# A change to a kernel

A Trainium2 kernel in raw Bass. Each change is traced through the code before it is run; then its result is given, and at the end why.

## The inputs

From the reference program:

~~~python
D_MODEL = 1024
BATCH = 1
SEQ = 256
DEPTH = 2
MEM_LEN = 256
HEAD_DIM = 64
SELF_WIDTH = 3 * D_MODEL // 4
N_MOBA_HEADS = SELF_WIDTH // HEAD_DIM
N_DIFF_HEADS = SELF_WIDTH // (2 * HEAD_DIM)
N_MEM_HEADS = 4
MEM_WIDTH = N_MEM_HEADS * HEAD_DIM
A_IN = 3 * SELF_WIDTH + MEM_WIDTH
B_IN = SELF_WIDTH + MEM_WIDTH
D_FF = 4 * D_MODEL
MOBA_BLOCK = 256
MOBA_TOPK = 3
Q_BLOCK = 128
MOBA_Q_CHUNK = 32
ROPE_THETA = 10000.0
EPS = 1e-6
NEG = -1e30
N_A_LAYERS = DEPTH // 2
N_B_LAYERS = DEPTH - N_A_LAYERS
DEPTH_2 = 1
CHUNK = 64
MIX_WIDTH = D_MODEL
A_WIDTH = MIX_WIDTH // 2
B_WIDTH = MIX_WIDTH - A_WIDTH
A_HEADS = A_WIDTH // HEAD_DIM
B_HEADS = B_WIDTH // HEAD_DIM
KV_LATENT = 128
IDX_HEADS = 4
IDX_DIM = 32
TOPK_MAX = 256
NUM_BUCKETS = 32
MAX_DISTANCE = 128
ROPE_BASE = 10000.0
RMS_EPS = 1e-6
GN_EPS = 1e-5
FFN_HIDDEN = ((-(-(8 * D_MODEL) // 3) + 255) // 256) * 256
IN_WIDTH = sum(IN_SIZES)
IN_OFFSETS = [int(o) for o in np.cumsum(IN_SIZES)[:-1]]
def setup_inputs(seed=0):
    out = dict(first_inputs(seed))
    for name, value in second_inputs(seed + 1).items():
        if name != "x":
            out[name + "_2"] = value
    return out
def setup_inputs(seed=0):
    import zlib
    import numpy as np
    out = dict(_drawn_inputs(seed))
    spreads = {}
    factors = {'a_lambda': 3.282,
     'a_mem_norm': 8.0,
     'kv_norm': 4.868,
     'b_norm_attn': 8.0,
     'b_mem_norm': 8.0,
     'q_norm_w_2': 8.0,
     'k_norm_w_2': 8.0,
     'kv_norm_w_2': 6.984,
     'rel_bias_2': 5.981,
     'ret_gn_w_2': 7.887,
     'ret_gn_b_2': 6.938,
     'norm2_w_2': 4.229}
    for name, (base, spread) in spreads.items():
        noise = np.random.default_rng([zlib.crc32(name.encode()), seed]).standard_normal(out[name].shape)
        drawn = base * np.exp(spread * noise) if base else spread * noise
        out[name] = __import__('jax').numpy.asarray(drawn.astype(out[name].dtype))
    for name, factor in factors.items():
        out[name] = (out[name] * factor).astype(out[name].dtype)
    return out
~~~

## The kernel

This version passes the check below. Parts that the changes do not touch are left out, as marked.

~~~python
from contextlib import ExitStack
import math
import numpy as np
import concourse.bass as bass
from concourse import mybir
F32 = mybir.dt.float32
F32R = mybir.dt.float32r
BF16 = mybir.dt.bfloat16
ACT = mybir.ActivationFunctionType
ALU = mybir.AluOpType
AX_X = mybir.AxisListType.X
P = 128
TOK = 256
NT = TOK // P
D = 1024
KT = D // P
DH = 64
COLS = 512
UK = 4
RING = 4
FRING = 3
AHEAD = 3
SELF = 768
DFF = 4096
CHUNKS = DFF // COLS
FFN = 2816
FCHUNK = 256
FCHUNKS = FFN // FCHUNK
EPS = 1e-6
GN_EPS = 1e-5
NEG = -1e30
BELOW = -3.0e38
TAKEN = -3.4e38
TOPK = 64
CONSTS = 16 * 12
STATS = 340
Q_QB, Q_KA, Q_IK, Q_C = 16, 20, 21, 22
MAX8 = 8
LAM_INIT = 0.8 - 0.6 * math.exp(-0.3 * 0)
SCALE = DH ** -0.5
IDX_SCALE = 32 ** -0.5
IDX_W_SCALE = 4 ** -0.5
SMALL = 292
GAINS = ["a_mem_norm", "b_mem_norm", "a_norm_attn", "a_norm_mlp", "kv_norm", "b_norm_attn",
         "b_norm_mlp", "norm1_w_2", "final_norm", "norm2_w_2"]
FIRST = 3
def shape_tables():
    half = DH // 2
# ... lines 49 to 69 left out
def build(nc, A, out):
    UNITS = []
    def unit(w, rows, cols, nk=UK):
        n = sum(c for _, c in cols)
        view = lambda r, k, c0, c: w[r:r + P * k, c0:c0 + c].rearrange("(k p) n -> p k n", p=P)
        if len(cols) == 1:
            h = nk // 2
            parts = [(view(rows + P * h * i, h, cols[0][0], n), slice(h * i, h * i + h), slice(0, n))
                     for i in range(2)]
        else:
            at, parts = 0, []
            for c0, c in cols:
                parts.append((view(rows, nk, c0, c), slice(0, nk), slice(at, at + c)))
                at += c
        un = Step()
# ... lines 85 to 87 left out
    def chunk_units(w, cols):
        return [unit(w, h * UK * P, cols) for h in range(2)]
    STEPS = []
# ... lines 91 to 95 left out
    def add(kind):
        st = Step()
        st.kind = kind
        STEPS.append(st)
        return st
    ctx = ExitStack()
    with ctx:
        def sb(name, shape, dt=F32):
            return ctx.enter_context(nc.sbuf_tensor(name, shape, dt))
        def sem(name):
            return ctx.enter_context(nc.semaphore(name))
        raw = sb("raw", [P, RING, UK * COLS])
        whi = sb("whi", [P, RING, UK * COLS], F32R)
        wlo = sb("wlo", [P, RING, UK * COLS], F32R)
        x = sb("x", [P, NT, D])
        set_hi = [sb(f"set{i}_hi", [P, KT, TOK], F32R) for i in range(2)]
        set_lo = [sb(f"set{i}_lo", [P, KT, TOK], F32R) for i in range(2)]
        o_nat = sb("o_nat", [P, NT, D])
        zq = sb("zq", [P, 2, NT, COLS])
        rt = sb("rope_tmp", [P, 2, COLS])
        qk = sb("qk", [P, 24, TOK])
        v = sb("v", [P, NT, SELF])
        e = sb("e", [P, 2, COLS])
        wT = sb("wT", [P, 2, COLS])
        memkv = sb("memkv", [P, 2, COLS])
        rope1 = sb("rope1_sb", [P, NT, 4 * 32])
        rope2 = sb("rope2_sb", [P, NT, 4 * 32])
# ... lines 123 to 129 left out
        kvn = sb("kvn", [P, P])
        qkn = sb("qkn", [P, 2, DH])
        wukv = sb("wukv", [P, 2, DH])
        dec = sb("dec", [P, NT, 16])
        selmask = sb("selmask", [P, NT, TOK], BF16)
        stat = sb("stat", [P, STATS])
        newton = sb("newton", [P, 2, 16])
        minus_half = sb("minus_half", [P, 16])
        junk1 = sb("junk1", [P, P], BF16)
        rel8 = sb("rel8", [32, 8])
        mem_nat = o_nat
        hidden = zq[:, 0, :, :]
        zs = o_nat[:, 0, 0:2 * SMALL].rearrange("p (t n) -> p t n", t=2)
        sn = o_nat[:, 1, 0:768].rearrange("p (t b n) -> p t b n", t=2, b=3)
        relu_dots = wT[:, :, :].rearrange("p a b -> p (a b)").rearrange("p (h n) -> p h n", h=4)
        score = [o_nat[:, 0, SMALL + 4:SMALL + 4 + P], e[:, 1, COLS - TOK:COLS]]
        work = wT[:, 1, COLS - TOK:COLS]
        btoep = [memkv[:, :, :].rearrange("p a b -> p (a b)").rearrange("p (h n) -> p h n", h=4),
                 set_lo[1][:, 0:4, :].bitcast(F32)]
        fgb = qk[:, 16:20, :].rearrange("p a b -> p (a b)")
        gn = zq[:, 0, :, :]
        query_sq = zq[:, 1, :, :]
        junk = wT[:, :, :].rearrange("p a b -> p (a b)").bitcast(BF16).rearrange("p (t n) -> p t n", t=NT)
        lamrow = rt[:, 0, 0:256].rearrange("p (a b d) -> p a b d", a=2, b=2)
        lamprod = rt[:, 0, 256:384].rearrange("p (a d) -> p a d", a=2)
        onehot = e[0:32, 0, :]
        biasvec = e[0:8, 1, :]
        grow = [qk[0:len(group) * KT, 23 - i, 0:P] for i, group in enumerate((GAINS[:FIRST], GAINS[FIRST:]))]
        headq = qk[:, 0:16, :].rearrange("p (b c) n -> p b c n", c=2)
        ncol = [0]
        def col(n):
            ncol[0] += n
            assert ncol[0] <= STATS, ncol
            return stat[:, ncol[0] - n:ncol[0]]
        pb = lambda n: ctx.enter_context(nc.psum_tensor(n, [P, COLS], F32))
        Pb = [pb(f"proj{i}") for i in range(2)]
        Tb = [pb(f"turn{i}") for i in range(2)]
        Sb = [pb(f"score{i}") for i in range(2)]
        Ob = [pb(f"outp{i}") for i in range(2)]
        for i in range(2):
            for b in "PTSO":
                free[b, i] = None
        landed = [sem(f"unit_landed{i}") for i in range(RING)]
        hi_done = sem("hi_done")
        lo_done = sem("lo_done")
        mul_done = sem("mul_done")
        t_full = sem("t_full")
        t_hi = sem("t_hi")
        t_evac = [sem(f"t_evac{i}") for i in range(2)]
        chunk_evac = sem("chunk_evac")
        rope_done = sem("rope_done")
        s_full = sem("s_full")
        nmax_done = sem("nmax_done")
        exp_done = sem("exp_done")
        w_done = sem("w_done")
        o_full = sem("o_full")
        osq_done = sem("osq_done")
        o_evac = sem("o_evac")
        resid_done = sem("resid_done")
        ss_done = sem("ss_done")
        rstd_done = sem("rstd_done")
        relu_done = sem("relu_done")
        relu2_done = sem("relu2_done")
        silu_done = sem("silu_done")
        dots_done = sem("dots_done")
        dots_used = sem("dots_used")
        sel_done = sem("sel_done")
        kava_done = sem("kava_done")
        ka_done = sem("ka_done")
        sn_done = sem("sn_done")
        qn_done = sem("qn_done")
        qsq_done = sem("qsq_done")
        decayed = sem("decayed")
        yc_done = sem("yc_done")
        ysq_done = sem("ysq_done")
        yn_done = sem("yn_done")
        ob_done = sem("ob_done")
        sum_done = sem("sum_done")
        inverse_done = sem("inverse_done")
        x_normed = sem("x_normed")
        dve_chain = sem("dve_chain")
        pool_chain = sem("pool_chain")
        heads_zeroed = sem("heads_zeroed")
        consts_made = sem("consts_made")
        mem_landed = [sem(f"mem_landed{i}") for i in range(2)]
        x_landed, consts_landed = sem("x_landed"), sem("consts_landed")
        gain_cols = sem("gain_cols")
        lam_sum, lam_exp, lam_done = sem("lam_sum"), sem("lam_exp"), sem("lam_done")
        gains_landed, gn_landed = [sem(f"gains_landed{i}") for i in range(2)], sem("gn_landed")
        bias_vec, bias_stored = sem("bias_vec"), sem("bias_stored")
        late_landed = sem("late_landed")
        bias_landed = sem("bias_landed")
        stored = sem("stored")
        bias_dram = nc.dram_tensor("bias_by_distance", (8, 512), F32, kind="Internal").ap()
        def turned(n):
            return t_evac[n % 2], n // 2 + 1
        def t_use():
            n = count.t
            count.t += 1
            return n
        def turn_operand(src, half, gains, ready, set_free, cols=None):
            st = add("turn_operand")
            st.src, st.half, st.gains, st.ready, st.set_free = src, half, gains, ready, set_free
            st.use, st.hi = [t_use(), t_use()], count.hi
            count.hi += 2
            return st.use
        split_next = [0]
        def split(u):
            while split_next[0] <= u:
                st = add("split")
                st.u = split_next[0]
                split_next[0] += 1
        def multiply(u, lhs, k0, use, bank, start, stop, hold=False, tiles=range(NT)):
            st = add("multiply")
            st.u, st.lhs, st.k0, st.use, st.bank, st.start = u, lhs, k0, use, bank, start
            st.stop, st.freed, st.tiles = stop, [free[bank, t] for t in range(NT)] if start else None, tiles
            if not hold:
                split(u + AHEAD)
        def multiply_around(action, *a):
            multiply(*a, hold=True, tiles=[0])
            done = action()
            multiply(*a, hold=True, tiles=[1])
            return done
        def half_around(action, us, h, lhs, use, bank="P"):
            done = multiply_around(action, us[h], lhs, UK * h, use, bank, h == 0, h == 1)
            split(us[h] + AHEAD)
            return done
        def evacuate(u, pieces, scale, slot_free=None, silu=False, bank="P"):
            st = add("evacuate")
            st.u, st.pieces, st.scale, st.chunk = u, pieces, scale, count.chunk
            st.slot_free, st.silu, st.bank = slot_free, silu, bank
            for t in range(NT):
                free[bank, t] = (chunk_evac, 2 * count.chunk + t + 1)
            count.chunk += 1
            return st
        def rope(slot, n, table):
            st = add("rope")
            st.slot, st.n, st.table, st.chunk, st.rope = slot, n, table, count.chunk, count.rope
            count.rope += 1
            return st
        def turn_heads(src, blocks, pieces, ready):
            st = add("turn_heads")
            st.src, st.blocks, st.pieces, st.ready = src, blocks, pieces, ready
            st.use = [t_use(), t_use()]
            return st.use
        LOW, HIGH, ALL = slice(0, DH), slice(DH, P), slice(0, P)
        tok = lambda t: slice(t * P, (t + 1) * P)
        def pairs(a, first, n):
            return [(ALL, slice(a, a + n), lambda t: qk[:, first:first + n, tok(t)])]
        def heads(a, first, n):
            return [(LOW, slice(a, a + n), lambda t: headq[LOW, first:first + n, 0, tok(t)]),
                    (HIGH, slice(a, a + n), lambda t: headq[HIGH, first:first + n, 1, tok(t)])]
        def s_use(release):
            n = count.s
            count.s += 1
            f = free["S", n % 2]
            free["S", n % 2] = release
            return n, f
        def o_use():
            n = count.o
            count.o += 1
            f = free["O", n % 2]
            free["O", n % 2] = (o_evac, n + 1)
            return n, f
        ITEMS = []
# ... lines 295 to 311 left out
        def mix(it):
            count.w += 1
            it.w = count.w
            st = add("mix")
            st.it = it
        def turn_weights(it):
            it.use = t_use()
            st = add("turn_weights")
            st.it = it
        def attend(it, vneed):
            it.o, it.o_free = o_use()
            it.vneed = vneed
            if it.kind == "diff":
                count.osq += 1
                it.osq = count.osq
            st = add("attend")
            st.it = it
            return it.o + 1
        def norm(pair):
            st = add("diff_norm")
            st.items, (st.oss, st.ors) = pair, pair[0].both
        def residual(half, bank, u, scale):
            st = add("residual")
            st.half, st.bank, st.u, st.scale, st.r = half, bank, u, scale, count.resid
            count.resid += 2
            for t in range(NT):
                free[bank, t] = (resid_done, st.r + t + 1)
            return st
        def statistics(src, ready, factor=None, kind="plain"):
            st = add("statistics")
            st.src, st.ready, st.n, st.ss, st.rs = src, ready, count.rstd, col(2), col(2)
            st.what, st.factor = kind, factor
            if kind == "final":
                st.ss2, st.r2 = col(2), col(2)
            st.sums = count.ss
            count.ss += 2 if kind == "final" else 1
            count.rstd += 2 if kind == "final" else 1
            st.n_done = count.rstd
            return st
# ... lines 351 to 360 left out
        qk2 = chunk_units(w, [(512, 256), (SELF + 512, 256)])
        def out_units(w, rows=(0, 512)):
            return [unit(w, r, [(c, COLS)]) for r in rows for c in (0, COLS)]
        def mul_chunk_half(us, h, lhs, uses, bank="P", mixed=()):
            multiply(us[h], lhs, UK * h, uses[h], bank, h == 0, h == 1, hold=True)
            for it in mixed:
                mix(it)
            split(us[h] + AHEAD)
        def turn_mem(name, h, free):
            return turn_operand(mem_nat, h, [(g_at(name), 1, UK * h)], (mem_landed[h], 16), free)[-1]
        def turn_x(h, name, s):
            return turn_operand(x, h, [(g_at(name), s, UK * h)], (x_landed, 16), None)[-1]
# ... lines 373 to 377 left out
        x1 = [half_around(lambda: turn_x(0, "a_norm_attn", 0), memA, 1, 1, m1[1])]
        def mem_pieces(slot):
            return [((0, 256), lambda t: zq[:, slot, t, 0:256]),
                    ((256, 512), lambda t: memkv[:, 1, t * 256:t * 256 + 256])]
        mk = memkv[:, 0, :].rearrange("p (b n) -> p b n", b=2)
        mem_keys = [(ALL, slice(0, 2), lambda t: mk[:, :, tok(t)])]
        def chunk_ready(ch):
            return lambda t: (chunk_evac, 2 * ch + t + 1)
        def rope_ready(r):
            return lambda t: (rope_done, 2 * r + t + 1)
# ... lines 388 to 406 left out
        def mem_item(p, t, qneed, kneed):
            return scores("mem", p, t, 6 + p, mk[:, p, :], max(qneed, kneed))
        def diff_item(h, t):
            return scores("diff", h, t, h, qk[:, 16 + h, :], h_use[h // 2])
        h_use = [turn_heads(zq[:, 1], [0, 1, 2, 3], qk_pieces(0), rope_ready(r0.rope))[-1]]
        zfree[1] = h_use[0] + 1
        multiply(v0[0], 0, 0, x1[0], "P", True, False, hold=True, tiles=[0])
# ... lines 414 to 416 left out
        multiply(v0[0], 0, 0, x1[0], "P", True, False, hold=True, tiles=[1])
# ... lines 418 to 446 left out
        def mul_mem(h, t):
            multiply(memB[h], 1, UK * h, mB[h], "P", h == 0, h == 1, hold=True, tiles=[t])
# ... lines 449 to 477 left out
            def last_items():
                done = around()
                attend(items[2], vneed)
                o_all = attend(items[3], vneed)
                if items[0].kind == "diff":
                    norm(items[2:4])
                return o_all, done
# ... lines 485 to 489 left out
        def out_tail(u, third, fourth, xset, gain):
            multiply(*third, "P", False, True, hold=True)
            r = residual(0, "P", third[0], None)
            split(u + AHEAD)
            a = multiply_around(lambda: turn_operand(x, 0, [(gain, xset, 0)], (resid_done, r.r + 2), 0)[-1],
                                *fourth, "S", False, True)
            r = residual(1, "S", fourth[0], None)
            split(third[0] + AHEAD)
            return a, r
        def memory_keys():
            return turn_heads(zq[:, 1], [0, 1], mem_keys, chunk_ready(memB_chunk))[-1]
# ... lines 501 to 503 left out
        def mlp_units(w_up, w_down):
            base = len(UNITS)
            up = lambda j: [unit(w_up, h * UK * P, [(j * COLS, COLS)]) for h in range(2)]
            down = lambda j: [unit(w_down, j * COLS, [(c * COLS, COLS)]) for c in range(2)]
            up(0)
            for j in range(CHUNKS - 1):
                up(j + 1)
                down(j)
            down(CHUNKS - 1)
            return base
# ... lines 514 to 533 left out
        def mlp_end(base, gain, scale):
            ul = base + 4 * CHUNKS - 2
            mlp_step = STEPS[-1]
            uset, xset = mlp_step.uset, mlp_step.hset
            multiply(ul, uset, 0, count.t - 1, "S", False, True, hold=True)
            r0 = residual(0, "S", ul, scale)
            split(ul + AHEAD)
            hidden_use = count.t - 1
            a = multiply_around(lambda: turn_operand(x, 0, [(gain, xset, 0)], (resid_done, r0.r + 2), 0)[-1],
                                ul + 1, uset, 0, hidden_use, "O", False, True)
            return a, residual(1, "O", ul + 1, scale), ul + 1
# ... lines 545 to 581 left out
        def causal_item(p, t):
            return scores("causal", p, t, p, qk[:, 16 + p, :], k_use if p < 4 else k2_use)
# ... lines 584 to 610 left out
        st = add("late_loads")
        st.o = count.o
# ... lines 613 to 615 left out
        at = 512 + SMALL
# ... lines 617 to 636 left out
        INDEX_BLOCK = [8, 10, 9, 11]
        index_q = lambda h: (lambda t: qk[32 * h:32 * h + 32, INDEX_BLOCK[h]:INDEX_BLOCK[h] + 1, tok(t)])
        def turn_small():
            return turn_heads(sn[:, :, :, :].rearrange("p t b n -> p t (b n)"), [0, 1, 2],
                              [(slice(32 * h, 32 * h + 32), slice(0, 1), index_q(h)) for h in range(4)] +
                              pairs(1, Q_IK, 2), lambda t: (sn_done, t + 1))[-1]
# ... lines 643 to 645 left out
        def index_scores(t):
            n = P * (t + 1)
            per = COLS // n
            st = add("index_scores")
            st.t, st.n, st.per, st.use, st.banks, st.dots = t, n, per, sn_use, [], count.dots
            st.m8, st.ind = col(8), col(4)
            for b in range(4 // per):
                count.dots += 1
                st.banks.append(s_use((dots_done, count.dots)))
            return st
        def retention_scores(p, after):
            st = add("retention_scores")
            st.p, st.use, st.banks, st.after = p, max(kb_use, qb_use), [], after
            for a in range(2):
                count.decayed += 1
                st.banks.append(s_use((decayed, count.decayed)))
        def retention_out(p):
            st = add("retention_out")
            st.p, st.need = p, vr_need
            st.o, st.o_free = o_use()
            return o_full, st.o + 1
        def idx_item(p, t):
            return scores("idx", p, t, p, qk[:, Q_KA, :], max(ka_use, qa_use))
        def select(ix, first, last):
            st = add("select")
            st.st, st.rounds = ix, (first, last)
        def step(kind, of):
            add(kind).st = of
        def tile(us, h, t, use):
            multiply(us[h], 0, UK * h, use[h], "P", h == 0, h == 1, hold=True, tiles=[t])
# ... lines 676 to 678 left out
        kava.use, kava.s, kava.ss, kava.rs = sn_use, s_use((kava_done, 1)), col(2), col(2)
# ... lines 680 to 728 left out
        st = add("gain_load")
        st.free = zfree[0]
# ... lines 731 to 746 left out
        multiply(ua, 1, UK, o2, "P", True, False, hold=True, tiles=[0])
# ... lines 748 to 750 left out
        multiply(ua, 1, UK, o2, "P", True, False, hold=True, tiles=[1])
# ... lines 752 to 764 left out
        def unit_gate(j, h):
            n = 2 * FCHUNK
            parts = [(A[nm][0][h * UK * P:(h + 1) * UK * P, j * FCHUNK:(j + 1) * FCHUNK]
                      .rearrange("(k p) n -> p k n", p=P), slice(0, UK), slice(i * FCHUNK, (i + 1) * FCHUNK))
                     for i, nm in enumerate(("w_gate_2", "w_up_2"))]
            un = Step()
            un.n, un.nk, un.parts = n, UK, parts
            UNITS.append(un)
            return len(UNITS) - 1
        def unit_fdown(j):
            return unit(A["w_down_2"][0], j * FCHUNK, [(0, D)], nk=2)
# ... lines 776 to 787 left out
        st = add("ffn")
        st.base, st.uset, st.hset, st.t0, st.hi0 = fbase, 1, 0, count.t, count.hi
        st.relu0, st.rs = count.relu2, rs_f
        st.freed = {b: [free[b, t] for t in range(NT)] for b in "PSO"}
        st = add("store")
        st.u, st.rs, st.r = len(UNITS) - 1, rs_f, count.resid
        N_UNITS = len(UNITS)
        slot, prev, fills = [], [], []
# ... lines 796 to 803 left out
        assert fbase % RING == 0
        def shaped(buf, u):
            un = UNITS[u]
            return buf[:, slot[u], 0:un.nk * un.n].rearrange("p (k n) -> p k n", k=un.nk)
# ... lines 808 to 810 left out
        def _(sp):
            def load(u):
                if prev[u] is not None:
                    sp.wait_ge(hi_done, prev[u] + 1)
                    sp.wait_ge(lo_done, prev[u] + 1)
                dst = shaped(raw, u)
                for src, ks, cs in UNITS[u].parts:
                    sp.dma_start(dst[:, ks, cs], src).then_inc(landed[slot[u]], 16)
            def load_mlp(base, w_up, w_down):
                with sp.Fori(0, CHUNKS - 1) as j:
                    for c in range(4):
# ... lines 822 to 825 left out
                        for i in range(2):
# ... lines 827 to 831 left out
                            sp.dma_start(dst[:, 2 * i:2 * i + 2, :], src.rearrange("(k p) n -> p k n", p=P))\
                              .then_inc(landed[slot[u]], 16)
            def load_ffn(base):
                with sp.Fori(1, FCHUNKS - 2) as j:
                    for c in range(3):
# ... lines 837 to 840 left out
                        for i in range(2):
# ... lines 842 to 845 left out
                            else:
                                src = A["w_down_2"][0][bass.ds(j * FCHUNK + i * P, P), :]
                                d_ = dst[:, i:i + 1, :]
                            sp.dma_start(d_, src.rearrange("(k p) n -> p k n", p=P)).then_inc(landed[slot[u]], 16)
            def load_gains(group):
                names = (GAINS[:FIRST], GAINS[FIRST:])[group]
                for i, g in enumerate(names):
                    g_ap = A[g] if len(A[g].shape) == 1 else A[g][0]
                    sp.dma_start(grow[group][i * KT:(i + 1) * KT, :], g_ap.rearrange("(k p) -> k p", p=P))\
                      .then_inc(gains_landed[group], 16)
            def load_constants():
                load_gains(1)
                def spread(dst, src):
                    sp.dma_start(dst, src.partition_broadcast(P)).then_inc(consts_landed, 16)
# ... lines 860 to 872 left out
            def load_memory(h):
                cols = slice(h * COLS, (h + 1) * COLS)
                sp.dma_start(mem_nat[:, :, cols], A["mem"][0][:, cols].rearrange("(t p) n -> p t n", p=P))\
                  .then_inc(mem_landed[h], 16)
# ... lines 877 to 904 left out
            def behind(ins):
                chain[0] += 1
                ins.then_inc(pool_chain, 1)
                pool.wait_ge(pool_chain, chain[0])
            def inverse_rms(dst, ss, n, eps=EPS):
                width = dst.shape[1]
                var, r2 = newton[:, 0, 0:width], newton[:, 1, 0:width]
                behind(pool.tensor_scalar(var, ss, 1.0 / n, eps, ALU.mult, ALU.add))
                behind(pool.tensor_tensor(dst, var, minus_half[:, 0:width], ALU.pow))
                behind(pool.tensor_tensor(r2, dst, dst, ALU.mult))
                behind(pool.tensor_tensor(r2, r2, var, ALU.mult))
                behind(pool.tensor_scalar(r2, r2, -0.5, 1.5, ALU.mult, ALU.add))
                return pool.tensor_tensor(dst, dst, r2, ALU.mult)
            sums = [0]
            def inverse_of_sums(dst, ss, n, eps=EPS):
                sums[0] += 1
                pool.wait_ge(sum_done, sums[0])
                inverse_rms(dst, ss, n, eps).then_inc(inverse_done, 1)
# ... lines 923 to 1000 left out
        def _(act):
            def split_hi(u):
                if u >= N_UNITS:
                    return
                act.wait_ge(landed[slot[u]], 32 * fills[u])
                if prev[u] is not None:
                    act.wait_ge(mul_done, 2 * prev[u] + 2)
                act.activation(shaped(whi, u), shaped(raw, u), ACT.Copy).then_inc(hi_done, 1)
            def split_hi_loop(u, j, j0, per):
                act.wait_ge(landed[slot[u]], j * 32 + (32 * fills[u] - 32 * j0))
                act.wait_ge(mul_done, j * (2 * per) + (2 * prev[u] + 2 - 2 * per * j0))
                act.activation(shaped(whi, u), shaped(raw, u), ACT.Copy).then_inc(hi_done, 1)
            def mlp_chunk(st, j, peel, last=False):
                u0 = st.base + 2 + AHEAD + (4 * peel)
                one = (lambda u: split_hi(u)) if isinstance(j, int) else (lambda u: split_hi_loop(u, j, peel, 4))
                one(u0)
                hidden_hi(st, j, UK, 2)
                one(u0 + 1)
                relu(j * 8 + (2 * st.base + 6))
                one(u0 + 2)
                if last:
                    hidden_hi(st, j + 1, 0, 2)
                one(u0 + 3)
            def relu(multiplied, bank=Pb):
                for t in range(NT):
                    act.wait_ge(mul_done, multiplied + (t + 1))
                    act.activation(hidden[:, t, :], bank[t][:], ACT.Relu).then_inc(relu_done, 1)
            def ffn_chunk(st, j, peel):
                u0 = st.base + 2 + AHEAD + 3 * peel
                one = (lambda u: split_hi(u)) if isinstance(j, int) else (lambda u: split_hi_loop(u, j, peel, 3))
                one(u0)
                hidden_hi(st, j, 0, 1)
                one(u0 + 1)
                silu(st, j * 6 + (2 * st.base + 6))
                one(u0 + 2)
            def hidden_hi(st, j, k0, per):
                for b in range(2):
                    act.wait_ge(t_full, j * 2 + (st.t0 + b + 1))
                    k = k0 + per * b
                    act.activation(set_hi[st.uset][:, k:k + per, :], Tb[(st.t0 + b) % 2][:, 0:per * TOK], ACT.Copy)\
                       .then_inc(t_hi, 1)
            def silu(st, multiplied, bank=Pb):
                for t in range(NT):
                    act.wait_ge(mul_done, multiplied + (t + 1))
                    act.activation(zq[:, 1, t, 0:FCHUNK], bank[t][:, 0:FCHUNK], ACT.Silu, scale=st.rs.rs[:, t:t + 1])\
                       .then_inc(silu_done, 1)
            def biases(h):
                return bass.AP(bias_dram.tensor, h * 512, [[1, P], [512, 4], [1, TOK]])
            banks = {"P": Pb, "S": Sb, "O": Ob}
            for st in STEPS:
# ... lines 1051 to 1069 left out
                elif st.kind == "turn_operand":
                    for b in range(2):
                        n = st.use[b]
                        act.wait_ge(t_full, n + 1)
                        if st.set_free and b == 0:
                            act.wait_ge(mul_done, st.set_free)
                        for g, s, k0 in st.gains:
                            k = k0 + 2 * b
                            if g is None:
                                ins = act.activation(set_hi[s][:, k:k + 2, :], Tb[n % 2][:], ACT.Copy)
                            else:
                                kk = 4 * st.half + 2 * b
                                act.wait_ge(gain_cols, 1 if g < FIRST * KT else 3)
                                for i in range(2):
                                    ins = act.activation(set_hi[s][:, k + i, :], Tb[n % 2][:, i * TOK:(i + 1) * TOK],
                                                         ACT.Copy, scale=gcol[:, g + kk + i:g + kk + i + 1])
                        ins.then_inc(t_hi, 1)
                elif st.kind == "evacuate":
                    act.wait_ge(rstd_done, st.scale.n_done)
                    for t in range(NT):
                        act.wait_ge(mul_done, 2 * st.u + t + 1)
                        if st.slot_free and t == 0:
                            act.wait_ge(t_full, st.slot_free)
# ... lines 1093 to 1096 left out
                elif st.kind == "turn_heads":
                    for t in range(NT):
                        n = st.use[t]
                        act.wait_ge(t_full, n + 1)
                        T = Tb[n % 2][:].rearrange("p (b n) -> p b n", b=4)
# ... lines 1102 to 1137 left out
                elif st.kind == "bias_load":
                    act.wait_ge(mul_done, 2 * st.u + 2)
                    for i in range(2):
                        act.dma_start(btoep[i], biases(4 * i)).then_inc(bias_landed, 16)
# ... lines 1142 to 1184 left out
        def _(pe):
            def wait(pair):
                if pair is not None:
                    pe.wait_ge(*pair)
            def wait_turned(n):
                wait(turned(n - 1))
                wait(turned(n))
            def products(out_, hi, lo, wh, wl, start, stop):
                pe.matmul(out_, hi, wh, start=start, stop=False)
                pe.matmul(out_, hi, wl, start=False, stop=False)
                return pe.matmul(out_, lo, wh, start=False, stop=stop)
            def half_unit(u, t, lhs, k0, out_, start, stop):
                n = UNITS[u].n
                wh, wl = shaped(whi, u), shaped(wlo, u)
                for k in range(UK):
                    ins = products(out_[:, 0:n], set_hi[lhs][:, k0 + k, tok(t)], set_lo[lhs][:, k0 + k, tok(t)],
                                   wh[:, k, :], wl[:, k, :], start and k == 0, stop and k == UK - 1)
                ins.then_inc(mul_done, 1)
            banks = {"P": Pb, "S": Sb, "O": Ob}
            def turn_gains(group):
                n = (FIRST, len(GAINS) - FIRST)[group] * KT
                pe.wait_ge(gains_landed[group], 16 * (n // KT))
                if group:
                    pe.wait_ge(gain_cols, 1)
                pe.transpose(Sb[gain_s[group] % 2][:, 0:n], grow[group], ident[0:n, 0:n]).then_inc(s_full, 1)
            def turn_bank(n, src, tiles):
                for i, k in enumerate(tiles):
                    for t in range(NT):
                        at = (i * NT + t) * P
                        ins = pe.transpose(Tb[n % 2][:, at:at + P], src(t, k), ident[:])
                ins.then_inc(t_full, 1)
            def hidden_block(t, k):
                return hidden[:, t, k * P:(k + 1) * P]
            def mlp_chunk(st, j, peel, first, last=False):
                u0 = st.base + 2 + 4 * peel
                at = lambda base, per: j * per + (base - per * peel)
                for h in range(2):
                    u = u0 + h
                    pe.wait_ge(lo_done, at(u + 1, 4))
                    for t in range(NT):
                        if h == 0 and first:
                            wait(st.freed["P"][t])
                        elif h == 0:
                            pe.wait_ge(relu2_done, at(st.relu0 + 2 * peel + t + 1, 2))
                        half_unit(u, t, st.hset, UK * h, Pb[t], h == 0, h == 1)
                    if h == 0:
                        hidden_turns(st, j)
                hidden_operand(st, j)
                for c, b in enumerate("SO"):
                    u = u0 + 2 + c
                    pe.wait_ge(lo_done, at(u + 1, 4))
                    for t in range(NT):
                        if first:
                            wait(st.freed[b][t])
                        half_unit(u, t, st.uset, UK, banks[b][t], first, False)
                    if last and c == 0:
                        hidden_turns(st, j + 1)
            def hidden_operand(st, j):
                for n in range(st.t0, st.t0 + 2):
                    pe.wait_ge(t_evac[n % 2], j + (n // 2 + 1))
            def hidden_turns(st, j):
                pe.wait_ge(relu2_done, j * 2 + (st.relu0 + 2))
                for b in range(2):
                    n = st.t0 + b
                    pe.wait_ge(t_evac[n % 2], j + n // 2)
                    turn_bank(st.t0 + b, hidden_block, [2 * b, 2 * b + 1])
            def ffn_down(st, u, k0, first, last, between=None):
                wh, wl = shaped(whi, u), shaped(wlo, u)
                for c, b in enumerate("SO"):
                    for t in range(NT):
                        if first:
                            wait(st.freed[b][t])
                        for k in range(2):
                            cs = slice(c * COLS, (c + 1) * COLS)
                            ins = products(banks[b][t][:], set_hi[st.uset][:, k0 + k, tok(t)],
                                           set_lo[st.uset][:, k0 + k, tok(t)],
                                           wh[:, k, cs], wl[:, k, cs], first and k == 0, last and k == 1)
                        if last or c == 1:
                            ins.then_inc(mul_done, 1)
                    if between and c == 0:
                        between()
            def ffn_turns(st, j):
                pe.wait_ge(relu2_done, j * 2 + (st.relu0 + 2))
                for b in range(2):
                    n = st.t0 + b
                    pe.wait_ge(t_evac[n % 2], j + n // 2)
                    turn_bank(st.t0 + b, hidden_block, [b])
            def ffn_chunk(st, j, peel, first, between=None):
                u0 = st.base + 2 + 3 * peel
                at = lambda base, per: j * per + (base - per * peel)
                for h in range(2):
                    u = u0 + h
                    pe.wait_ge(lo_done, at(u + 1, 3))
                    for t in range(NT):
                        if h == 0 and first:
                            wait(st.freed["P"][t])
                        elif h == 0:
                            pe.wait_ge(relu2_done, at(st.relu0 + 2 * peel + t + 1, 2))
                        half_unit(u, t, st.hset, UK * h, Pb[t], h == 0, h == 1)
                    if h == 0:
                        ffn_turns(st, j)
                hidden_operand(st, j)
                pe.wait_ge(lo_done, at(u0 + 3, 3))
                ffn_down(st, u0 + 2, 0, first, False, between)
            for st in STEPS:
                if st.kind == "setup":
                    pe.wait_ge(consts_made, 1)
                    turn_gains(0)
                elif st.kind == "constants":
                    pe.wait_ge(consts_made, 5)
                    turn_gains(1)
                    pe.wait_ge(consts_landed, CONSTS)
                    pe.matmul(Sb[bias_s[0] % 2][0:8, :], rel8[:], onehot, start=True, stop=True).then_inc(s_full, 1)
                elif st.kind == "turn_operand":
                    wait(st.ready)
                    for b in range(2):
                        n = st.use[b]
                        if n >= 2:
                            wait(turned(n - 2))
                        k0 = UK * st.half + 2 * b
                        turn_bank(n, lambda t, k: st.src[:, t, k * P:(k + 1) * P], [k0, k0 + 1])
                elif st.kind == "multiply":
                    wait_turned(st.use)
                    pe.wait_ge(lo_done, st.u + 1)
                    for t in st.tiles:
                        if st.start:
                            wait(st.freed[t])
                        half_unit(st.u, t, st.lhs, st.k0, banks[st.bank][t], st.start, st.stop)
                elif st.kind == "turn_heads":
                    for t in range(NT):
                        n = st.use[t]
                        pe.wait_ge(*st.ready(t))
                        wait(turned(n - 2))
                        for i, b in enumerate(st.blocks):
                            ins = pe.transpose(Tb[n % 2][:, i * P:(i + 1) * P], st.src[:, t, b * P:(b + 1) * P],
                                               ident[:])
                        ins.then_inc(t_full, 1)
                elif st.kind == "scores":
                    it = st.it
                    wait_turned(it.need)
                    wait(it.s_free)
                    if it.kind == "idx":
                        pe.wait_ge(sel_done, it.t + 1)
                        pe.wait_ge(bias_landed, 32)
                    S = Sb[it.s % 2]
                    for c in range(2):
                        o = c * it.n
                        ins = pe.matmul(S[:, o:o + it.n], headq[:, it.q, c, tok(it.t)], it.k[:, 0:it.n],
                                        start=True, stop=it.kind == "mem")
                        if it.kind == "idx":
# ... lines 1335 to 1342 left out
                elif st.kind == "turn_weights":
                    it = st.it
                    if it.kind == "diff":
                        pe.wait_ge(w_done, it.w)
                    else:
                        pe.wait_ge(exp_done, it.exp + 1)
                    wait(turned(it.use - 2))
                    nb = it.n // P * (1 if it.kind == "diff" else 2)
                    for b in range(nb):
                        ins = pe.transpose(Tb[it.use % 2][:, b * P:(b + 1) * P], e[:, it.buf, b * P:(b + 1) * P],
                                           ident[:])
                    ins.then_inc(t_full, 1)
                elif st.kind == "attend":
                    it = st.it
                    wait(turned(it.use))
                    wait(it.o_free)
                    pe.wait_ge(*it.vneed)
                    nk = it.n // P
                    O = Ob[it.o % 2]
                    for c in range(1 if it.kind == "diff" else 2):
                        for k in range(nk):
                            b = c * nk + k
# ... lines 1365 to 1371 left out
                            elif it.kind == "causal":
                                val = v[:, k, h * DH:(h + 1) * DH]
                            else:
                                val = v[:, k, 512:512 + DH]
                            ins = pe.matmul(dst, wt, val, start=k == 0, stop=k == nk - 1)
# ... lines 1377 to 1382 left out
                elif st.kind == "index_scores":
                    wait_turned(st.use)
                    for b, (s, freed) in enumerate(st.banks):
                        wait(freed)
                        for i in range(st.per):
                            h = b * st.per + i
                            ins = pe.matmul(Sb[s % 2][:, i * st.n:(i + 1) * st.n], qk[:, INDEX_BLOCK[h], tok(st.t)],
                                            qk[:, Q_IK, 0:st.n], start=True, stop=True)
                        ins.then_inc(s_full, 1)
                elif st.kind == "shared_kv":
                    wait_turned(st.use)
                    s, freed = st.s
                    wait(freed)
                    for t in range(NT):
                        ins = pe.matmul(Sb[s % 2][:, tok(t)], qk[:, Q_C, tok(t)],
                                        wukv[:, :, :].rearrange("p a b -> p (a b)"), start=True, stop=True)
                    ins.then_inc(s_full, 1)
                elif st.kind == "retention_scores":
                    wait_turned(st.use)
                    for a, (s, freed) in enumerate(st.banks):
                        wait(freed)
                        n = TOK - a * P
                        for c in range(2):
# ... lines 1406 to 1408 left out
                elif st.kind == "retention_out":
                    pe.wait_ge(*st.need)
                    pe.wait_ge(decayed, 2 * st.p + 2)
                    wait(st.o_free)
                    for t in range(NT):
                        for c in range(2):
# ... lines 1415 to 1431 left out
        def _(dve):
            chain = [0]
            def behind(ins):
                chain[0] += 1
                ins.then_inc(dve_chain, 1)
                dve.wait_ge(dve_chain, chain[0])
            def split_lo(u, hi=None):
                if u >= N_UNITS:
                    return
                dve.wait_ge(hi_done, u + 1 if hi is None else hi)
                dve.tensor_tensor(shaped(wlo, u), shaped(raw, u), shaped(whi, u), ALU.subtract).then_inc(lo_done, 1)
            inverses = [0]
            def wait_inverse():
                inverses[0] += 1
                dve.wait_ge(inverse_done, inverses[0])
            def relu2(st, j, bank=Pb):
                for t in range(NT):
                    dve.wait_ge(relu_done, j * 2 + (st.relu0 + t + 1))
                    dve.tensor_tensor(hidden[:, t, :], hidden[:, t, :], bank[t][:], ALU.mult).then_inc(relu2_done, 1)
            def gated(st, j, bank=Pb):
                for t in range(NT):
                    dve.wait_ge(silu_done, j * 2 + (t + 1))
                    dve.tensor_tensor(hidden[:, t, 0:FCHUNK], zq[:, 1, t, 0:FCHUNK], bank[t][:, FCHUNK:2 * FCHUNK],
                                      ALU.mult).then_inc(relu2_done, 1)
            def hidden_lo(st, j, k0, per):
                for b in range(2):
                    dve.wait_ge(t_hi, j * 2 + (st.hi0 + b + 1))
                    ks = slice(k0 + per * b, k0 + per * b + per)
                    dve.tensor_tensor(set_lo[st.uset][:, ks, :], Tb[(st.t0 + b) % 2][:, 0:per * TOK]
                                      .rearrange("p (k n) -> p k n", k=per), set_hi[st.uset][:, ks, :],
                                      ALU.subtract).then_inc(t_evac[(st.t0 + b) % 2], 1)
            def mlp_chunk(st, j, peel, last=False):
                u0 = st.base + 2 + AHEAD + 4 * peel
                hi = lambda u: j * 4 + (u + 1 - 4 * peel)
                split_lo(u0, hi(u0))
                hidden_lo(st, j, UK, 2)
                split_lo(u0 + 1, hi(u0 + 1))
                relu2(st, j + 1)
                split_lo(u0 + 2, hi(u0 + 2))
                if last:
                    hidden_lo(st, j + 1, 0, 2)
                split_lo(u0 + 3, hi(u0 + 3))
            def ffn_chunk(st, j, peel):
                u0 = st.base + 2 + AHEAD + 3 * peel
                hi = lambda u: j * 3 + (u + 1 - 3 * peel)
                split_lo(u0, hi(u0))
                hidden_lo(st, j, 0, 1)
                split_lo(u0 + 1, hi(u0 + 1))
                gated(st, j + 1)
                split_lo(u0 + 2, hi(u0 + 2))
# ... lines 1482 to 1484 left out
            for st in STEPS:
# ... lines 1486 to 1513 left out
                elif st.kind == "turn_operand":
                    for b in range(2):
                        n = st.use[b]
                        dve.wait_ge(t_hi, st.hi + b + 1)
                        for g, s, k0 in st.gains:
                            k = k0 + 2 * b
                            T = Tb[n % 2][:].rearrange("p (k n) -> p k n", k=2)
# ... lines 1521 to 1539 left out
                elif st.kind == "scores":
                    it = st.it
                    dve.wait_ge(s_full, it.s + 1)
                    S = Sb[it.s % 2][:, 0:2 * it.n].rearrange("p (c n) -> p c n", c=2)
# ... lines 1544 to 1558 left out
                elif st.kind == "attend":
                    it = st.it
                    O = Ob[it.o % 2][:, 0:P]
# ... lines 1562 to 1574 left out
                elif st.kind == "residual":
                    if st.scale is not None:
                        dve.wait_ge(rstd_done, st.scale.n_done)
                    for t in range(NT):
                        dve.wait_ge(mul_done, 2 * st.u + t + 1)
                        xs = x[:, t, st.half * COLS:(st.half + 1) * COLS]
                        if st.scale is None:
# ... lines 1582 to 1635 left out
                elif st.kind == "index_sum":
                    ix = st.st
                    t, n = ix.t, ix.n
                    behind(dve.tensor_scalar(ix.ind, zs[:, t, 2 * P + 32:SMALL], IDX_W_SCALE, None, ALU.mult))
                    dve.wait_ge(dots_done, ix.dots + len(ix.banks))
                    sc = score[t]
                    behind(dve.tensor_scalar(sc, relu_dots[:, 0, 0:n], ix.ind[:, 0:1], None, ALU.mult))
# ... lines 1643 to 1720 left out
                elif st.kind == "store":
                    dve.wait_ge(rstd_done, st.rs.n_done)
                    for i, (c, t) in enumerate((c, t) for c in range(2) for t in range(NT)):
                        dve.wait_ge(mul_done, 2 * st.u + i + 1)
                        xs = x[:, t, c * COLS:(c + 1) * COLS]
                        dve.scalar_tensor_tensor(out=xs, in0=bank_of["SO"[c]][t][:], scalar=st.rs.rs[:, t:t + 1],
                                                 in1=xs, op0=ALU.mult, op1=ALU.add).then_inc(resid_done, 1)
def kernel(**inputs):
    import concourse.bacc as bacc
    from concourse.bass_utils import run_bass_kernel_spmd
    nc = bacc.Bacc("TRN2", target_bir_lowering=False, num_devices=1)
    arrays, aps = {}, {}
    for name, a in [*inputs.items(), *shape_tables().items()]:
        a = np.ascontiguousarray(a)
        arrays[f"in_{name}"] = a
        aps[name] = nc.dram_tensor(f"in_{name}", a.shape, mybir.dt.from_np(a.dtype), kind="ExternalInput").ap()
    out = nc.dram_tensor("out_0", (1, TOK, D), F32, kind="ExternalOutput").ap()
    build(nc, aps, out)
    return run_bass_kernel_spmd(nc, [arrays], core_ids=[0]).results[0]["out_0"]
~~~

## The check

Each version is built for the chip and then run in the instruction-level simulator with its race detector on. The run must end, and the outputs must be finite and agree with the reference within bounds. A version can fail by a data race, a semaphore race, a deadlock, NaN or inf, wrong values, a read of memory that it has not written, or a refusal by the build. The simulator fills memory that was never written with NaN and refuses most reads of bytes that still belong to an earlier tile. The race detector takes semaphore waits and drains, with what follows from them, as order. Queue order serves between TensorE's matmuls and transposes, except in the row-tile case below; on another engine it does not order a compute instruction's write after an earlier compute instruction's read, whatever the distance. It also counts as data races, when nothing orders them, two engines on one PSUM bank and 32-partition quadrant, reads included; two matmuls from different row tiles of one tiling mode into one bank and quadrant; and two Pool instructions in which different Q7 cores both read or both write the same 16 partitions, the cores being counted from each operand's start partition. A wait on an engine's compute instruction covers its earlier compute instructions. Most reads of SBUF or PSUM bytes last written under another tensor's name are refused, padding included.

## Change 1, to the kernel above

~~~diff
--- before.py
+++ after.py
@@ -1263,6 +1263,27 @@
                             ins.then_inc(mul_done, 1)
                     if between and c == 0:
                         between()
+            HALVES = [slice(0, DH), slice(DH, P)]
+            def ffn_down_halves(st, u, first):
+                wh, wl = shaped(whi, u), shaped(wlo, u)
+                slots = [(b, c, t) for c, b in enumerate("SO") for t in range(NT)]
+                if first:
+                    for b, c, t in slots:
+                        wait(st.freed[b][t])
+                def half(rows, slot, m):
+                    b, c, t = slots[slot % 4]
+                    k, part = m // 3, m % 3
+                    cs = slice(c * COLS, (c + 1) * COLS)
+                    x_part = (set_hi, set_hi, set_lo)[part][st.uset][HALVES[rows], k, tok(t)]
+                    w_part = (wh, wl, wh)[part][HALVES[rows], k, cs]
+                    opens = first and m == 0 and (slot < 2 if rows == 0 else slot < 4)
+                    return pe.matmul(banks[b][t][:], x_part, w_part, start=opens, stop=False)
+                for slot in range(4):
+                    for m in range(6):
+                        half(0, slot, m)
+                        ins = half(1, slot + 2, m)
+                    if slot % 2:
+                        ins.then_inc(mul_done, 1)
             def ffn_turns(st, j):
                 pe.wait_ge(relu2_done, j * 2 + (st.relu0 + 2))
                 for b in range(2):
@@ -1285,7 +1306,10 @@
                         ffn_turns(st, j)
                 hidden_operand(st, j)
                 pe.wait_ge(lo_done, at(u0 + 3, 3))
-                ffn_down(st, u0 + 2, 0, first, False, between)
+                if between:
+                    ffn_down(st, u0 + 2, 0, first, False, between)
+                else:
+                    ffn_down_halves(st, u0 + 2, first)
             for st in STEPS:
                 if st.kind == "setup":
                     pe.wait_ge(consts_made, 1)
~~~

### Trace

1. The diff by hunk.
   - Hunk 1 adds `HALVES` (partitions 0-63 and 64-127) and `ffn_down_halves`. It touches `set_hi`/`set_lo[st.uset]`, `whi`/`wlo` through `shaped`, PSUM banks `Sb[0]`, `Sb[1]`, `Ob[0]`, `Ob[1]`, the waits in `st.freed`, and `mul_done`.
   - Hunk 2 changes the end of `ffn_chunk`: with `between` the old `ffn_down` runs, otherwise the new function runs.

2. Shapes and operands. `unit_fdown` builds `unit(..., [(0, D)], nk=2)`, so n = 1024 and nk = 2. `shaped(whi, u)` is then [128, 2, 1024], which fills the 2048 elements of one ring slot. `wh[0:64, k, cs]` is [64, 512]. `set_hi[st.uset][0:64, k, tok(t)]` is [64, 128], with `st.uset` = 1 from `st.uset, st.hset ... = fbase, 1, 0`. For m = 0..5, k = 0,0,0,1,1,1 and part = 0,1,2,0,1,2. The pairs are hi·wh, hi·wl, lo·wh, the same three terms as `products`. Both operands of a call start at the same partition, 0 or 64, which are legal row tile starts by the Trainium skill's TensorE page. The output is [128, 512] F32, one whole bank. `k0` was 0 in the old call, and the new code uses k directly. Operands are in order.

3. Are all contributions made exactly once? `slots` is 0 = S0, 1 = S1, 2 = O0, 3 = O1.
   - Loop slot 0: rows 0 write S0, rows 1 write slots[2] = O0.
   - Loop slot 1: rows 0 write S1, rows 1 write O1.
   - Loop slot 2: rows 0 write O0, rows 1 write slots[4 % 4] = S0.
   - Loop slot 3: rows 0 write O1, rows 1 write slots[5 % 4] = S1.
   Each bank gets 6 matmuls of each half of the contraction, so the sums are complete: 48 matmuls in all.

4. Do the start flags clear a partial sum? With `first`, rows 0 open at slot argument 0 and 1 (S0, S1), m = 0. Rows 1 open when the argument is below 4, so at 2 and 3 (O0, O1). Rows 1 with arguments 4 and 5 do not open, nor do rows 0 with 2 and 3. Each bank is opened once, by its first matmul, over all 128 output partitions. Without `first` nothing opens and all accumulate. The numbers stay right if the adds land one after another.

5. Freed banks. With `first`, all four `wait(st.freed[b][t])` come before any matmul; the old code took them per bank. Taking the recorded releases together adds no dependency on this function's own output. No cycle appears.

6. Semaphore counts. Old `ffn_down` with `last` False increments only when c == 1: two increments, after O0 and O1. The new loop increments after loop slot 1 and loop slot 3: two again. A weight-slot writer, with a wait such as `act.wait_ge(mul_done, 2 * prev[u] + 2)`, needs the second increment, attached to the very last matmul of loop slot 3, m = 5. The Trainium skill's TensorE page says matmuls complete in program order, and a wait on that one covers the earlier ones. The first increment arrives before slots 2 and 3 are finished, but the printed split waits ask for both. The `ffn_chunk` on ScalarE waits `j * 6 + (2 * st.base + 6)` plus t + 1: three units per chunk with two increments each, so the base stays correct. Counts hold.

7. Who reaches the new branch? Lines calling `ffn_chunk` on TensorE are left out, so which chunks have `between` is not shown. `between` defaults to None, and the last-chunk form with `between` resembles `if last and c == 0: hidden_turns(st, j + 1)`. The diff routes the default, which the loop over chunks plausibly uses, to the new function. If it is reached at all, the following holds in every call.

8. Row tiles within one loop slot. At loop slot 0, `half(0, 0, m)` writes S0 from rows 0-63 and `half(1, 2, m)` writes O0 from rows 64-127. These are different banks, so that pair is safe even when concurrent. At slot 1 the pair is S1 and O1, also apart. At slots 2 and 3 the pairs are O0/S0 and O1/S1, apart as well. The rotation by two closes the suspicion for adjacent calls.

9. Row tiles across loop slots. O0 is written by rows 64-127 in loop slot 0; the last such call is m = 5, call number 12. Then rows 0-63 write O0 in loop slot 2, m = 0, call number 25. Both have K = 64 and M = 128, so they are the two row tiles of one tiling mode, into the same bank and all four quadrants. What orders them?
   - Between them are loop slot 1's 12 matmuls into S1 and O1, with no `pe.wait_ge` and no drain.
   - The `mul_done` increment after loop slot 1 is only an increment, and TensorE does not wait on it before slot 2.
   - Queue order serves on TensorE except across row tiles of one tiling mode in one bank and quadrant, and the check states exactly this exception. The Trainium skill's PSUM page says different row tiles may not access one bank at the same time and that software must synchronise them.
   The same holds for S0: rows 0 in slot 0, then rows 1 in slot 2 at call 26. S1 and O1 repeat it between slots 1 and 3.

10. Could distance or completion order close this? In-order completion means the adds would probably come out right in value, since 12 matmuls of 512 columns sit between. That speaks against wrong values, but the detector takes waits and drains as order across row tiles, and none is printed. The pair stays unordered.

11. Across chunks: the next chunk's K = 128 matmuls into P sit behind `relu2_done` and `lo_done` waits. `hidden_operand` waits `t_evac` before the next down projection, a chain running through P multiplies issued after this function. Reentry is therefore ordered by waits, and only the order inside the call is open.

12. Weighing. Operands, flags, coverage and counts are sound, so neither a hang nor wrong values is expected. The fault is that both row tiles accumulate into each of the four banks with no wait between loop slots 0 and 2, or 1 and 3. It is met on the first call of the new function. The remaining doubt is whether the detector counts a pair this far apart, and whether some call lacks `between`. The forecast is a data race on a PSUM bank.

Verdict before the run: it fails with a data race (chance of passing: 14 in 100).

### Result

The version failed with a data race.

~~~text
PsumBankConflict: PSUM bank conflict (core 0): PE WRITE(outp0) and the earlier PE WRITE(outp0) both use PSUM bank 6, partitions 0-31, and nothing orders them: the earlier instruction is PE instruction #3649 and engine PE is only synchronized with PE instructions through #3613. PSUM collision: two Tensor Engine matmuls from different row tiles (stationary operands at SBUF partitions 64 and 0, tiling mode 64x128) write the same PSUM bank quadrant (partitions 0-127 and 0-127) without ordering. The PE array runs different row tiles of one tiling mode concurrently; on trn2 this is NRT error 1004 (PSUM_COLLISION) at 4 or more fp32 columns per matmul and silently wrong sums at 1-2 columns.
Prior Instruction I-5915 :  PE Matmult out=[dt.float32@outp0_set:[[512, 128], [1, 512]]] in=[dt.float32r@whi_set+527872:[[8192, 64], [1, 512]], dt.float32r@set1_lo_set+131328:[[2048, 64], [1, 128]]] start_tensor_calc=False stop_tensor_calc=False tile_size=(64, 128) tile_position=(64, 0) 
Current Instruction I-5928 :  PE Matmult out=[dt.float32@outp0_set:[[512, 128], [1, 512]]] in=[dt.float32r@whi_set+2560:[[8192, 64], [1, 512]], dt.float32r@set1_hi_set:[[2048, 64], [1, 128]]] start_tensor_calc=False stop_tensor_calc=False tile_size=(64, 128) tile_position=(0, 0) 
~~~

## Trying a fix

Step 9 found this: PE instruction I-5915 writes `outp0` from partition 64 in loop slot 0, and I-5928 writes it from partition 0 in loop slot 2, without a wait. One wait before slot 2 on the first `mul_done` increment orders all four banks; for unit `u0 + 2` that count is `at(2 * (u0 + 2) + 1, 6)`.

~~~diff
--- before.py
+++ after.py
@@ -1265,5 +1265,5 @@
                         between()
             HALVES = [slice(0, DH), slice(DH, P)]
-            def ffn_down_halves(st, u, first):
+            def ffn_down_halves(st, u, first, opened):
                 wh, wl = shaped(whi, u), shaped(wlo, u)
                 slots = [(b, c, t) for c, b in enumerate("SO") for t in range(NT)]
@@ -1280,4 +1280,6 @@
                     return pe.matmul(banks[b][t][:], x_part, w_part, start=opens, stop=False)
                 for slot in range(4):
+                    if slot == 2:
+                        pe.wait_ge(mul_done, opened)
                     for m in range(6):
                         half(0, slot, m)
@@ -1310,5 +1312,5 @@
                     ffn_down(st, u0 + 2, 0, first, False, between)
                 else:
-                    ffn_down_halves(st, u0 + 2, first)
+                    ffn_down_halves(st, u0 + 2, first, at(2 * (u0 + 2) + 1, 6))
             for st in STEPS:
                 if st.kind == "setup":
~~~

The wait covers every matmul of slots 0 and 1, so slots 2 and 3 find their banks settled, while each slot's pair still uses two banks. The count follows two increments per unit and six per chunk, and the increment is queued before the wait, so no deadlock is expected. The next call is ordered by `t_evac` for transposes issued after this one. The main risk is a left-out call or a fault hidden by the first; both seem small. Chance of passing: 88 in 100.

The patched version passed the check.

The run confirms that a wait before slot 2 orders the row tiles and that the count `at(2 * (u0 + 2) + 1, 6)` is reached; the patched version was not run on a chip. It cures the fault and keeps the paired calls, with slightly more order than needed: slot 2 shares banks only with slot 0, yet it also waits for slot 1.

## Why change 1 failed

The deciding rule is in the check, the message and the Trainium skill's PSUM page: queue order does not serve between matmuls from different row tiles of one tiling mode into one bank and quadrant. Old `ffn_down` used full K = 128 operands, so it had no second row tile and queue order was enough.

A chip run was not made. The skill calls concurrent row tiles on one bank error 1004, but its TensorE page says matmuls start and end in program order, and 12 others lie between, so actual overlap is unclear.

The trace in hindsight. Step 9 decided it, and steps 4 and 6 hold. One step is loose: step 11, "a chain running through P multiplies issued after this function". The P multiplies whose gated result `ffn_turns` transposes were issued before the earlier call. The `t_evac` waits in `hidden_operand` follow from the Tb transposes of `ffn_turns`, through `t_full`, `t_hi` and the subtract; those transposes are issued after the earlier call, so the order across calls still holds, in the patched version too. Step 7 rested on left-out callers and a guess; the result shows the branch is reached. The result also settles step 12's doubt: the detector counts a pair with 12 matmuls between.

To carry over. When matmuls from different row tiles of one tiling mode write the same PSUM bank and quadrant, list for each bank its writes from each row tile and require, at every switch of tile, a drain or a completion wait, which may come through other engines; rotating the banks separates only neighbouring calls.
